# A change to a kernel

A Trainium2 kernel in raw Bass. Each change is traced through the code before it is run; then its result is given, and at the end why.

## The inputs

From the reference program:

~~~python
D_MODEL = 1024
BATCH = 1
SEQ = 1024
DEPTH = 1
EPS = 1e-6
NEG_INF = -1e30
A_HEADS = 8
A_HEAD_DIM = 64
A_WIDTH = A_HEADS * A_HEAD_DIM
DILATED_PATTERNS = ((128, 1), (512, 4), (2048, 16))
A_BLOCK = 64
REL_BUCKETS = 32
REL_MAX_DISTANCE = 1024
B_HEADS = 8
B_Q_LORA = 256
B_KV_LORA = 128
B_QK_NOPE = 64
B_QK_ROPE = 32
B_V_DIM = 64
B_WIDTH = B_HEADS * B_V_DIM
ROPE_THETA = 10000.0
B_Q_BLOCK = 128
MIX_WIDTH = A_WIDTH + B_WIDTH
IN_PROJ_WIDTH = 3 * A_WIDTH + B_Q_LORA + B_KV_LORA + B_QK_ROPE
N_GROUPS = 4
EXPERTS_PER_GROUP = 8
N_EXPERTS = N_GROUPS * EXPERTS_PER_GROUP
TOP_K_IN_GROUP = 2
EXPERT_FF = 256
MOE_BLOCK = 128
DEPTH_2 = 2
N_EVEN = (DEPTH_2 + 1) // 2
N_ODD = DEPTH_2 // 2
RET_HEADS = 4
RET_DK = 64
RET_DV = 128
RET_CHUNK = 128
ROPE_BASE = 10000.0
SB_HEADS = 8
SB_DH = 64
SB_BLOCK = 128
HG_HEADS = 4
HG_DK = 128
HG_DV = 128
HG_CHUNK = 16
LRU_WIDTH = 512
LRU_BLOCKS = 8
LRU_BW = LRU_WIDTH // LRU_BLOCKS
CONV_W = 4
LRU_C = 8.0
RET_QK = RET_HEADS * RET_DK
def setup_inputs(seed=0):
    out = dict(first_inputs(seed))
    for name, value in second_inputs(seed + 1).items():
        if name != "x":
            out[name + "_2"] = value
    return out
def setup_inputs(seed=0):
    import zlib
    import numpy as np
    out = dict(_drawn_inputs(seed))
    spreads = {}
    factors = {'b_router_group': 4.819,
     'b_router_expert': 5.334,
     'conv_b_2': 3.436,
     'lru_b_a_2': 61.721,
     'lru_b_x_2': 33.888,
     'post_norm_w_2': 2.67}
    for name, (base, spread) in spreads.items():
        noise = np.random.default_rng([zlib.crc32(name.encode()), seed]).standard_normal(out[name].shape)
        drawn = base * np.exp(spread * noise) if base else spread * noise
        out[name] = __import__('jax').numpy.asarray(drawn.astype(out[name].dtype))
    for name, factor in factors.items():
        out[name] = (out[name] * factor).astype(out[name].dtype)
    return out
~~~

## The kernel

This version passes the check below. Parts that the changes do not touch are left out, as marked.

~~~python
import math
from contextlib import ExitStack, contextmanager
import numpy as np
import concourse.bass as bass
from concourse import mybir
F32 = mybir.dt.float32
F32R = mybir.dt.float32r
U32 = mybir.dt.uint32
ALU = mybir.AluOpType
ACT = mybir.ActivationFunctionType
AX = mybir.AxisListType
P = 128
D = 1024
S = 1024
NT = S // P
# ... lines 16 to 21 left out
    def sb(self, name, shape, dt=F32):
        return self.ctx.enter_context(self.nc.sbuf_tensor(name, shape, dt))
# ... lines 24 to 31 left out
    st = Stage(nc)
# ... lines 33 to 40 left out
HI, LO = 0, 1
PARTS = ((HI, HI), (HI, LO), (LO, HI))
def product(pe, out, n, a, b, before=None):
# ... lines 44 to 49 left out
def project(nc, name, hT, nk, chunks, gain=None, also=None, ring=NT, nraw=2, beside=None, front=None):
# ... lines 51 to 64 left out
    plain = [(base[g] + j) % ring for g, ch in enumerate(chunks) for j in range(groups(ch)) if "split" not in ch]
    before_chunk = [sum(groups(c) for c in chunks[:g] if "split" not in c) for g in range(N + 1)]
    nst = [[16 * plain[:before_chunk[g] + j].count(slot(g, j)) for j in range(groups(ch))] for g, ch in enumerate(chunks)]
    def outs(x):
        per = [ch["outs"] for ch in chunks if "split" in ch for _ in range(groups(ch))]
# ... lines 70 to 74 left out
    with stage(nc) as st:
        raw = st.sb(name + "_raw", [P, nraw, nk, BANK])
        w = st.sb(name + "_w", [P, 2, 2, nk, BANK], F32R)
        cut = any("split" in ch for ch in chunks)
# ... lines 79 to 82 left out
        cuts = [sum(groups(c) for c in chunks[:g] if "split" in c) for g in range(N)]
# ... lines 84 to 98 left out
        def split_stores(eng, g):
            if "split" not in chunks[g]:
                return
            for j in range(groups(chunks[g])):
                x = cuts[g] + j
                eng.wait_ge(cut_lo, x + 1)
                for o in range(2):
                    if o == 1:
                        eng.wait_ge(copied[slot(g, j)], uses[g][j] + 1)
                    for dst, src in chunks[g]["split"](parts, x % 2, o, j):
                        eng.dma_start(dst, src).then_inc(cut_out[x % 2], 16)
        with nc.Block() as block:
            @block.sync
            def _(sp):
# ... lines 113 to 121 left out
                for g, ch in enumerate(chunks):
# ... lines 123 to 126 left out
                    if g == 0 and by_k:
                        (dst, src), = ch["load"]
                        for k in range(nk):
                            sp.dma_start(raw[:, 0, k, dst], src[:, k, :]).then_inc(k_in[k], 16)
# ... lines 131 to 133 left out
                    for dst, src in ch["load"]:
                        sp.dma_start(raw[:, g % nraw, 0:ks[g][1], dst], src).then_inc(raw_in[g % nraw], 16)
# ... lines 136 to 200 left out
            def finish_act(act, g, j):
                ch, u = chunks[g], slot(g, j)
                m, n = size(ch)
                if "split" in ch:
# ... lines 205 to 218 left out
            def finish_dve(dve, g, j):
                ch, u = chunks[g], slot(g, j)
                m, n = size(ch)
                if "split" in ch:
# ... lines 223 to 233 left out
            def buffers_free(eng, g):
                if cut and small and g == 1:
                    eng.wait_ge(small.stored, 16)
                if cut and g > 0 and "split" in chunks[g - 1] and "split" not in chunks[g]:
                    for u in range(2):
                        eng.wait_ge(cut_out[u], outs(cuts[g]))
                if g > 0 and "split" in chunks[g] and "split" not in chunks[g - 1]:
# ... lines 241 to 244 left out
            def _(act):
# ... lines 246 to 271 left out
                for u in range(2):
                    if cut:
                        act.wait_ge(cut_out[u], outs(sum(groups(c) for c in chunks if "split" in c)))
# ... lines 275 to 320 left out
def queries_to(twice, low):
    def pairs(parts, x, o, j):
        tt = slice((j % 2) * BANK, (j % 2 + 1) * BANK)
        r0 = j // 2 * P
        for b in range(2):
            hi = parts[64 * b:64 * b + 64, x, o, HI, :].bitcast(F32)
            yield twice[o, j // 2 * 2 + b].rearrange("(a d) s -> d a s", a=2)[:, :, tt], hi.unsqueeze(1).to_broadcast([64, 2, BANK])
# ... lines 328 to 335 left out
class Rows:
    def __init__(self, nc, st, name, ident, width, loads, groups, hT=None, y_psum=None, post=None,
# ... lines 338 to 345 left out
        sb = lambda n, shape=(P, ns, width), dt=F32: st.sb(name + n, list(shape), dt)
# ... lines 347 to 358 left out
        self.half = sb("_half", (P, 1))
# ... lines 360 to 389 left out
    def load(self, sp, t):
# ... lines 391 to 403 left out
        for c0, w, src in self.loads:
            sp.dma_start(self.x[:, u, c0:c0 + w], src(t)).then_inc(self.tile_in[u], 16)
        for c0, w, src in self.gate or []:
            sp.dma_start(self.gt[:, u, c0:c0 + w], src(t)).then_inc(self.tile_in[u], 16)
# ... lines 408 to 410 left out
    def pool_begin(self, pool):
        pool.memset(self.half[:, :], -0.5).then_inc(self.half_ok, 1)
        pool.wait_ge(self.half_ok, 1)
    def pool_y(self, pool, t):
        u = t % self.ns
        if self.post is not None:
# ... lines 417 to 419 left out
            pool.tensor_tensor(self.rs[:, u, 7:8], self.ms[:, u, 7:8], self.half[:, :], ALU.pow).then_inc(self.y_rs, 1)
    def pool_x(self, pool, t):
        u = t % self.ns
        if self.ng:
# ... lines 424 to 430 left out
            pool.tensor_tensor(self.rs[:, u, 0:self.ng], self.ms[:, u, 0:self.ng], self.half[:, :].to_broadcast([P, self.ng]),
                               ALU.pow).then_inc(self.rs_ok, 1)
    def act_y(self, act, t):
        if self.post is not None:
            if self.y_psum is not None:
                src, done, _ = self.y_psum
                act.wait_ge(done, t + 1)
                src = src(t)
            else:
                act.wait_ge(self.summed, t + 1)
                src = self.y[:, t % self.ns, :]
# ... lines 442 to 444 left out
            act.activation(junk, src, ACT.Square, accum_out=self.ss[:, t % self.ns, 7:8]).then_inc(self.y_sq, 1)
# ... lines 446 to 602 left out
def mix_out(nc, name, ident, hT, w_out, gain, front, back, nr=4, order=tuple(range(8))):
    with stage(nc) as st:
# ... lines 605 to 616 left out
        with nc.Block() as block:
# ... lines 618 to 648 left out
            def _(act):
                def hi(i0, i1):
# ... lines 651 to 656 left out
                hi(0, 6)
                f.act_turn(act, 0)
                hi(6, 8)
# ... lines 660 to 664 left out
            def _(dve):
                def lo(i0, i1):
# ... lines 667 to 673 left out
                lo(0, 2)
                f.dve_z(dve, 0)
                lo(2, 5)
                f.dve_turn(dve, 0)
                lo(5, 8)
# ... lines 679 to 681 left out
            def _(pe):
                def half(pe, t, n, first):
# ... lines 684 to 694 left out
                def multiply(pe, t):
# ... lines 696 to 700 left out
                    half(pe, t, 0, False)
                    half(pe, t, 1, False).then_inc(y_done, 1)
                half(pe, 0, 0, True)
                f.pe_turn(pe, 1)
                half(pe, 0, 1, False).then_inc(y_done, 1)
# ... lines 706 to 771 left out
class Latent:
    ROWS, GROUPS = 4, 20
    def __init__(self, st, A, C, scr, ident, w, lead):
        self.lead = lead
        self.A, self.C, self.scr, self.ident, self.w = A, C, scr, ident, w
        sb = lambda n, *shape: st.sb("la_" + n, [P, *shape])
# ... lines 778 to 783 left out
        self.half, self.gcol = sb("half", 1), sb("gcol", 3)
# ... lines 785 to 831 left out
    def load_kv(self, sp, part):
        kv = self.A["w_kv_up"][0].rearrange("p (h c) -> p h c", c=128)
        if part == 0:
# ... lines 835 to 837 left out
        sp.dma_start(self.wkv[part].rearrange("p (h c) -> p h c", h=8), kv[:, :, 64 * part:64 * part + 64]).then_inc(
            self.raw_in[1 + part], 16)
# ... lines 840 to 891 left out
    def gpsimd(self, pool):
# ... lines 893 to 897 left out
        pool.memset(self.half[:, :], -0.5).then_inc(self.half_ok, 1)
# ... lines 899 to 902 left out
        for dst, src in ((a, krT[0:32, :]), (b, krT[32:64, :]), (c, self.C["mla_cosT"][0:32, :]), (s_, self.C["mla_sinT"][0:32, :])):
            for q in range(4):
                pool.dma_start(dst[32 * q:32 * q + 32, :], quarter(src)[q]).then_inc(self.kr_in, 16)
        pool.wait_ge(self.half_ok, 1)
        for t in range(NT):
# ... lines 908 to 911 left out
            pool.tensor_tensor(self.rs[:, t, :], self.ms[:, t, :], self.half[:, :].to_broadcast([P, 2]), ALU.pow).then_inc(self.rs_ok, 1)
# ... lines 913 to 947 left out
    def split_parts(self, i):
        if i in (1, 3):
            part = self.wkv[i // 2]
            return [(lambda q: self.w[q][:, 2, :], part, 2)]
        out = []
        for k in range(2):
            src = self.wq[:, k, :].rearrange("p (h c) -> p h c", h=8)
            if i == 0:
                out.append((lambda q, k=k: self.w[q][:, k, :].rearrange("p (h c) -> p h c", h=8), src[:, :, 0:64], k))
                continue
            for a, c0, s0, n in ((0, 0, 64, 32), (1, 0, 80, 16), (1, 16, 64, 16)):
                out.append((lambda q, k=k, a=a, c0=c0, n=n: self.w[q][:, k, 256 * a:256 * a + 256].rearrange(
                    "p (h c) -> p h c", h=8)[:, :, c0:c0 + n], src[:, :, s0:s0 + n], k))
        return out
    def scalar(self, act, T):
# ... lines 963 to 992 left out
        if i is not None:
# ... lines 994 to 998 left out
            for dst, src, k in self.split_parts(i):
                act.activation(dst(HI), src, ACT.Copy, scale=self.gcol[:, k:k + 1]).then_inc(self.whi_ok, 1)
# ... lines 1001 to 1006 left out
    def vector(self, dve, T):
# ... lines 1008 to 1042 left out
        if i is not None:
            if i == 0:
                dve.wait_ge(self.gain_in, 32)
            for n, (dst, src, k) in enumerate(self.split_parts(i)):
                dve.wait_ge(self.whi_ok, self.splits[i] + n + 1)
                dve.scalar_tensor_tensor(out=dst(LO), in0=src, scalar=self.gcol[:, k:k + 1], in1=dst(HI).bitcast(F32),
                                         op0=ALU.mult, op1=ALU.subtract).then_inc(self.wlo_ok, 1)
def dilated_attention(nc, ident, hT, bias, qk, v_src, near, apart, stat, beside):
    q_src, ql_src, k_src = qk
# ... lines 1052 to 1055 left out
    with stage(nc) as st:
# ... lines 1057 to 1072 left out
        sps = [st.ps(f"aa_s{j}", [P, BANK]) for j in range(3)]
# ... lines 1074 to 1083 left out
        with nc.Block() as block:
# ... lines 1085 to 1146 left out
            def _(pe):
                pe.wait_ge(keys_ok, 4)
                for T in range(TT + 3):
                    if T < TT:
# ... lines 1151 to 1158 left out
                        for o in range(2):
                            s = sps[T % 3][:, o * QW:(o + 1) * QW]
# ... lines 1161 to 1192 left out
            def _(dve):
# ... lines 1194 to 1197 left out
                for T in range(TT + 3):
                    lat.vector(dve, T)
                    if T < TT:
# ... lines 1201 to 1209 left out
                        for a in range(2):
                            dve.tensor_tensor_reduce(out=sc[:, T % 2, a, :], in0=sps[T % 3][:, a * QW:(a + 1) * QW], in1=tile_bias[a][:, ::-1],
# ... lines 1212 to 1254 left out
        self.st = st.sb("mg_st", [P, NT, 2, 2, 8])
# ... lines 1256 to 1300 left out
def softmax_attention(nc, name, ident, heads, scale, q_src, k_src, v_src, out, rope, lead, merge=None):
# ... lines 1302 to 1306 left out
    with stage(nc) as st:
# ... lines 1308 to 1316 left out
        sps = [st.ps(f"{name}_s{s}", [P, S]) for s in range(2)]
# ... lines 1318 to 1327 left out
        with nc.Block() as block:
# ... lines 1329 to 1370 left out
            def _(pool):
                def split_lo(u, done, hi):
                    def lo(dst, raw, n, total):
                        pool.tensor_tensor(dst, raw, dst.bitcast(F32), ALU.subtract).then_inc(lo_ok, n)
                        done(total)
                    hi(1)
                    lo(qs[64:P, u, :], qraw[64:P, u, :], 4, 4)
                    hi(2)
# ... lines 1379 to 1381 left out
                    hi(3)
                    lo(rqs[64:P, u, :], rqraw[64:P, u, :], 2, 8)
# ... lines 1384 to 1393 left out
            def _(pe):
                def body(l, T):
                    if active(T, 0, total):
# ... lines 1397 to 1401 left out
                        for c in range(2):
                            cc = slice(c * BANK, (c + 1) * BANK)
                            pe.matmul(sps[l % 2][:, cc], qs[:, u, ii], kh[:, u, cc], start=True, stop=False)
                            pe.matmul(sps[l % 2][:, cc], qs[:, u, ii], kl[:, u, cc], start=False, stop=False)
                            mm = pe.matmul(sps[l % 2][:, cc], rqs[:, u, ii], krs[:, cc], start=False, stop=True)
# ... lines 1407 to 1432 left out
            def _(dve):
                def body(l, T):
                    if active(T, 0, total):
                        u, i = l // T8, l % T8
                        dve.wait_ge(s_done, T + 1)
                        dve.reduce_max(mx[:, l:l + 1], sps[l % 2][:, :], AX.X).then_inc(max_done, 1)
# ... lines 1439 to 1462 left out
            def _(act):
# ... lines 1464 to 1468 left out
                def body(l, T):
# ... lines 1470 to 1474 left out
                    if active(T, 0, total):
                        act.wait_ge(nm_done, T + 1)
                        reached(act, turned_b, T - 3)
                        act.activation(p[:, l % 4, :], sps[l % 2][:, :], ACT.Exp, bias=nm[:, l:l + 1], scale=scale,
                                       accum_out=rs[:, l:l + 1]).then_inc(p_done, 1)
                        n, ahead = l % T8 - 1, 9 - l % T8
                        if 0 <= n < nhi and active(T + ahead - 1, 0, total):
# ... lines 1482 to 1487 left out
def first_attention(nc, A, C, scr, ident, hT):
# ... lines 1489 to 1492 left out
    with stage(nc) as st:
        bias = Biases(st, scr["table"])
        project(nc, "pa", hT, 8, [
            dict(kind="row", width=512, load=columns(w_in, 1024, 512), dst=to_rows(scr["va"], 0, 512)),
            dict(kind="T", width=512, load=columns(w_in, 0, 512), split=queries_to(scr["q2"], scr["ql"]), outs=6),
            dict(kind="T", width=512, load=columns(w_in, 512, 512), split=keys_to(scr["k2"]), outs=4),
# ... lines 1499 to 1507 left out
    heads_of = lambda src, h0=0: lambda h: src[bass.ds(h * 64 + h0, 64), :]
    values_of = lambda src: lambda h: src[:, bass.ds(h * 64, 64)].rearrange("(t p) d -> p t d", p=P)
# ... lines 1510 to 1532 left out
def constants():
    half, exact = 16, 8
# ... lines 1535 to 1537 left out
    large = exact + (np.log(np.maximum(n, 1) / exact) / math.log(1024 / exact) * (half - exact)).astype(np.int32)
    bucket = np.where(rel > 0, half, 0) + np.where(n < exact, n, np.minimum(large, half - 1))
# ... lines 1540 to 1553 left out
    c["before"] = np.concatenate([np.triu(np.ones((P, P)), 1), np.tile(pos, (P, 1)), row_of,
                                  np.tile(S * np.arange(1.0, 17), (P, 1))], 1).astype(np.float32)
# ... lines 1556 to 1579 left out
def route(nc, ident, hT, A, C, gates, idx, over, weights):
    with stage(nc) as st:
# ... lines 1582 to 1614 left out
        with nc.Block() as block:
# ... lines 1616 to 1660 left out
            def _(dve):
# ... lines 1662 to 1688 left out
                def pick(src, mx, pm, eq, pri, hot):
                    step(dve.reduce_max(mx[:, :], src[:, :, :], AX.X))
                    step(dve.tensor_tensor(eq[:, :, :], src[:, :, :], mx[:, :].unsqueeze(2).to_broadcast(E8), ALU.is_equal))
# ... lines 1692 to 1784 left out
def experts(nc, ident, xn, A, hT, idx, y, over, weights):
    raw, wd, xg, gu_in, wd_in = weights.raw, weights.wd, weights.xg, weights.gu_in, weights.wd_in
    store = hT[:, :, :, :].rearrange("p a k s -> p (a k s)")
    def split(b, part):
        o = (b % 2) * 8192 + part * 4096
        return store[:, o:o + 4096].rearrange("p (k g n) -> p k g n", k=8, g=2)
    with stage(nc) as st:
# ... lines 1792 to 1817 left out
        with nc.Block() as block:
# ... lines 1819 to 1870 left out
            def _(pe):
                for s in range(BLOCKS + 2):
# ... lines 1873 to 1888 left out
                    if 0 <= b < BLOCKS:
# ... lines 1890 to 1893 left out
                        product(pe, gu[b % 2][:, :], 8, lambda p, k: xT[:, b % 2, p, k, :],
                                lambda q, k: split(b, q)[:, k, :, :].rearrange("p g n -> p (g n)")).then_inc(gu_ok, 1)
# ... lines 1896 to 1931 left out
            def _(act):
                for s in range(BLOCKS + 2):
# ... lines 1934 to 1939 left out
                    if s < BLOCKS:
# ... lines 1941 to 1943 left out
                        for g in range(2):
                            act.activation(split(s, HI)[:, :, g, :], raw[:, s % NW, g, :].rearrange("p (k n) -> p k n", k=8),
# ... lines 1946 to 1966 left out
            def _(dve):
                for s in range(BLOCKS + 2):
                    if s < BLOCKS:
                        for g in range(2):
                            dve.wait_ge(w_hi, 2 * s + g + 1)
                            dve.tensor_tensor(split(s, LO)[:, :, g, :], raw[:, s % NW, g, :].rearrange("p (k n) -> p k n", k=8),
                                              split(s, HI)[:, :, g, :].bitcast(F32), ALU.subtract).then_inc(w_lo, 1)
# ... lines 1974 to 2018 left out
def retention(nc, ident, rows_in, C, out):
# ... lines 2020 to 2022 left out
    with stage(nc) as st:
# ... lines 2024 to 2036 left out
        sps = [st.ps(f"re_s{i}", [P, BANK]) for i in range(2)]
        ops = [st.ps(f"re_o{i}", [P, BANK]) for i in range(2)]
        kv = st.ps("re_kv", [P, BANK])
        consts_in, m1, rotated, decayed, turned, T_ok, s_ok, sc_ok, o_ok, kv_ok, state_ok, ob_ok = (
            st.sem("re_" + n) for n in ("consts", "m1", "rotated", "decayed", "turned", "T_ok", "s_ok", "sc_ok", "o_ok", "kv_ok",
# ... lines 2042 to 2044 left out
        with nc.Block() as block:
# ... lines 2046 to 2076 left out
            def _(pe):
                for s in range(NT + 1):
# ... lines 2079 to 2112 left out
                    if s < NT:
# ... lines 2114 to 2117 left out
                        for h in range(RH):
                            p0, j = 64 * (h % 2), h // 2
                            mm = pe.matmul(sps[h % 2][:, j * P:(j + 1) * P], qkT[p0:p0 + 64, u, 2 + j, :], qkT[p0:p0 + 64, u, j, :],
                                           start=True, stop=True)
                        mm.then_inc(s_ok, 1)
            @block.vector
            def _(dve):
# ... lines 2125 to 2134 left out
                for s in range(NT + 1):
# ... lines 2136 to 2154 left out
                    if s < NT:
                        u = s % 2
                        dve.wait_ge(s_ok, s + 1)
                        for q in range(2):
                            dve.tensor_tensor(by_parity(sc[:, u, :], q), sps[q][:, 0:2 * P].rearrange("p (j n) -> p j n", j=2),
# ... lines 2160 to 2174 left out
def stick_breaking(nc, ident, heads, qkT_in, v_in_d, C, out):
# ... lines 2176 to 2178 left out
    with stage(nc) as st:
# ... lines 2180 to 2191 left out
        sps = [st.ps(f"sb_s{s}", [P, S]) for s in range(2)]
# ... lines 2193 to 2204 left out
        with nc.Block() as block:
# ... lines 2206 to 2240 left out
            def _(pe):
                pe.wait_ge(far_ok, 2)
                def body(l, T):
                    if active(T, 0, total):
# ... lines 2245 to 2248 left out
                        for c0 in range(0, widths[i], BANK):
                            cc = slice(c0, min(widths[i], c0 + BANK))
                            last = cc.stop == widths[i]
                            pe.matmul(sps[l % 2][:, cc], qs[:, u, i * P:(i + 1) * P], kh[:, u, cc], start=True, stop=False)
                            mm = pe.matmul(sps[l % 2][:, cc], qs[:, u, i * P:(i + 1) * P], kl[:, u, cc], start=False, stop=not last)
                            if last:
                                mm = pe.matmul(sps[l % 2][:, i * P:(i + 1) * P], eye[:, :], far[:, :], start=False, stop=True)
# ... lines 2256 to 2286 left out
            def _(act):
# ... lines 2288 to 2292 left out
                def body(l, T):
                    if active(T, 0, total):
# ... lines 2295 to 2297 left out
                        act.activation(be[:, l % 4, 0:n], sps[l % 2][:, 0:n], ACT.Sigmoid, scale=0.125).then_inc(be_ok, 1)
                        act.wait_ge(be_ok, T + 1)
                        act.activation(sps[l % 2][:, 0:n], sps[l % 2][:, 0:n], ACT.Sigmoid, scale=-0.125).then_inc(om_ok, 1)
# ... lines 2301 to 2315 left out
            def _(dve):
# ... lines 2317 to 2327 left out
                def body(l, T):
# ... lines 2329 to 2334 left out
                    if active(T, 0, total):
                        n = widths[l % T8]
                        dve.wait_ge(om_ok, T + 1)
                        reached(dve, w_ok, T - 1)
                        dve.tensor_tensor_scan(pr[:, l % 2, S - n:S][:, ::-1], sps[l % 2][:, 0:n][:, ::-1], ones[:, 0:n], 1.0,
                                               ALU.mult, ALU.mult).then_inc(pr_ok, 1)
                        if l % T8 == 4 and active(T + 4, 0, total):
                            split_lo(1 - l // T8, T + 4 + 8)
                    if active(T, 4, total):
                        m = (l - 4) % TURN
                        u, i = m // T8, m % T8
                        reached(dve, pv_done, T - 3)
                        if i == 0:
                            dve.wait_ge(stored[u], T - 4 - 8 * u + 16)
                        dve.tensor_copy(o[:, u, i, :], ops[m % 2][:, 0:DV]).then_inc(o_done, 1)
                tiles(dve, total, 8, 4, body)
            @block.gpsimd
            def _(pool):
                def body(l, T):
                    if active(T, 0, total):
                        n = widths[l % T8]
                        pool.wait_ge(be_ok, T + 1)
                        pool.wait_ge(pr_ok, T + 1)
                        reached(pool, turned_b, T - 3)
                        pool.tensor_tensor(w[:, l % 4, 0:n], be[:, l % 4, 0:n], pr[:, l % 2, S - n + 1:S + 1],
                                           ALU.mult).then_inc(w_ok, 1)
                tiles(pool, total, 8, 0, body)
HH = 4
LEVELS = [64, 32, 16, 8, 4, 2, 1]
def hgrn2(nc, ident, fT_in, v_in, C, out, beside):
    NL = len(LEVELS)
    HB = P // 2
    UC = NT // 2
    U = UC * P
    NU = HH * 2
    NG_ = HH * NT
    LEVELS_OF = ((0,), (1, 2), (3, 4), (5, 6))
    with stage(nc) as st:
        q = st.sb("hg_q", [P, 2, S])
# ... lines 2374 to 2383 stand in the diff
        sT = st.sb("hg_sT", [P, 2, HB])
        cross = st.sb("hg_cross", [P, 2, HB])
        vt, vb = st.sb("hg_vt", [P, 2, NT, P]), st.sb("hg_vb", [P, 2, NT, P])
        kr = st.sb("hg_kr", [P, 2, P])
        state = st.sb("hg_state", [P, 2, P])
        ob = st.sb("hg_ob", [P, 2, NT, P])
        sps = [st.ps(f"hg_s{i}", [P, BANK]) for i in range(2)]
        tps, ops, kvs = st.ps("hg_t", [P, BANK]), st.ps("hg_o", [P, BANK]), st.ps("hg_kv", [P, BANK])
        lf, bm = st.ps("hg_lf", [P, U]), st.ps("hg_bm", [P, U])
        xps = st.ps("hg_x", [P, BANK])
        lru = beside(st)
        f_in = [st.sem(f"hg_f_in{u}") for u in range(2)]
        qv_in = [st.sem(f"hg_qv_in{u}") for u in range(2)]
        stored = [st.sem(f"hg_stored{u}") for u in range(2)]
        (consts_in, ones_ok, k_ok, az_ok, ez_ok, ln_ok, lf_ok, b_ok, df_ok, ex_ok, qk_ok, dl_ok, eb_ok, el_ok, qb_ok, kb_ok,
         s_ok, ms_ok, sT_ok, cross_ok, halves_ok, bm_ok, turned, kr_ok, o_ok, kv_ok, state_ok, ob_ok, state0) = (
            st.sem("hg_" + n) for n in ("consts", "ones_ok", "k_ok", "az_ok", "ez_ok", "ln_ok", "lf_ok", "b_ok", "df_ok", "ex_ok",
                                        "qk_ok", "dl_ok", "eb_ok", "el_ok", "qb_ok", "kb_ok", "s_ok", "ms_ok", "sT_ok", "cross_ok", "halves_ok", "bm_ok", "turned",
                                        "kr_ok", "o_ok", "kv_ok", "state_ok", "ob_ok", "state0"))
        def split(x, m):
            return x.rearrange("p (n h m) -> p n h m", h=2, m=m)
        def of_unit(buf, n):
            return buf[:, (n // 2) % 2, (n % 2) * U:(n % 2 + 1) * U]
        def chunk(G):
            return G // UC, G // NT, G % NT, slice(G % UC * P, (G % UC + 1) * P)
        def schedule(step, prep):
            for part in range(4):
                prep(0, part)
# ... lines 2412 to 2420 stand in the diff
                def load_f(h):
                    u = h % 2
                    if h >= 2:
                        sp.wait_ge(lf_ok, 2 * (h - 1))
                        sp.wait_ge(k_ok, h - 1)
                    sp.dma_start(f[:, u, :], fT_in[512 + h * P:512 + (h + 1) * P, :]).then_inc(f_in[u], 16)
                def load_qv(h):
                    u = h % 2
                    if h >= 2:
                        sp.wait_ge(o_ok, NT * (h - 1))
                        sp.wait_ge(kv_ok, NT * (h - 1))
                        sp.wait_ge(qb_ok, 2 * (h - 1))
                    sp.dma_start(q[:, u, :], fT_in[h * P:(h + 1) * P, :]).then_inc(qv_in[u], 16)
                    vr = v_in[:, h * P:(h + 1) * P].rearrange("(t p) d -> p t d", p=P)
                    sp.dma_start(vv[:, u, :, :], vr).then_inc(qv_in[u], 16)
                    sp.dma_start(vt[0:HB, u, :, :], vr[0:HB]).then_inc(qv_in[u], 16)
                    sp.dma_start(vb[HB:P, u, :, :], vr[HB:P]).then_inc(qv_in[u], 16)
                load_f(0)
                load_qv(0)
                sp.dma_start(mask[:, :, :], C["levels"]).then_inc(consts_in, 16)
                load_f(1)
                load_qv(1)
                lru.load(sp)
                for h in range(HH):
                    if h + 2 < HH:
                        load_f(h + 2)
                        load_qv(h + 2)
                    sp.wait_ge(ob_ok, NT * (h + 1))
                    sp.dma_start(out[:, h * P:(h + 1) * P].rearrange("(t p) d -> p t d", p=P), ob[:, h % 2, :, :]).then_inc(stored[h % 2], 16)
                sp.wait_ge(stored[0], 32)
                sp.wait_ge(stored[1], 32)
            @block.scalar
            def _(act):
                def logs(h, part):
                    fh = f[:, h % 2, :]
                    if part == 0:
                        act.wait_ge(f_in[h % 2], 16 * (h // 2 + 1))
                        if h >= 2:
                            act.wait_ge(s_ok, NT * (h - 1))
                            act.wait_ge(qk_ok, 4 * NL * (h - 1))
                            act.wait_ge(kb_ok, 2 * (h - 1))
                        k_of = kk[:, 2 * h % 4:2 * h % 4 + 2, :].rearrange("p a n -> p (a n)")
                        act.activation(k_of, fh, ACT.Sigmoid, scale=-1.0).then_inc(k_ok, 1)
                    elif part == 1:
                        if h >= 1:
                            act.wait_ge(ln_ok, h)
                        act.activation(az[:, :], fh, ACT.Abs).then_inc(az_ok, 1)
                        act.wait_ge(az_ok, h + 1)
                        act.activation(ez[:, :], az[:, :], ACT.Exp, scale=-1.0).then_inc(ez_ok, 1)
                    else:
                        act.wait_ge(ez_ok, h + 1)
                        if h >= 1:
                            act.wait_ge(lf_ok, 2 * h)
                        act.activation(ln[:, :], ez[:, :], ACT.Ln, bias=1.0).then_inc(ln_ok, 1)
                def prep(n, part):
                    if part == 0:
                        act.wait_ge(b_ok, UC * (n + 1))
                        if n >= 1:
                            act.wait_ge(dl_ok, n)
                        act.activation(bm[:, :], b[:, :], ACT.Copy).then_inc(bm_ok, 1)
                    for l in LEVELS_OF[part]:
                        g = n * NL + l
                        act.wait_ge(df_ok, 2 * (g + 1))
                        if g >= 2:
                            act.wait_ge(qk_ok, 2 * (g - 1))
                        act.activation(ex[:, g % 2, :], df[:, g % 2, :], ACT.Exp).then_inc(ex_ok, 1)
                    if part == 3:
                        act.wait_ge(b_ok, UC * (n + 1))
                        if n >= 2:
                            act.wait_ge(state_ok, UC * (n - 1))
                            act.wait_ge(qb_ok, n - 1)
                        act.activation(eb[:, n % 2, :], b[:, :], ACT.Exp).then_inc(eb_ok, 1)
                        act.wait_ge(dl_ok, n + 1)
                        if n >= 1:
                            act.wait_ge(kb_ok, n)
                        act.activation(el[:, :], dl[:, :], ACT.Exp).then_inc(el_ok, 1)
                def step(G):
                    if G < NG_:
                        act.wait_ge(s_ok, G + 1)
                        if G >= 2:
                            act.wait_ge(o_ok, G - 1)
                        act.activation(cross[0:HB, G % 2, :], xps[0:HB, 0:HB], ACT.Copy).then_inc(cross_ok, 1)
                        act.wait_ge(turned, G + 1)
                        if G >= 2:
                            act.wait_ge(kv_ok, G - 1)
                        act.activation(kr[:, G % 2, :], tps[:, 0:P], ACT.Copy).then_inc(kr_ok, 1)
                    if G >= 1:
                        _, h, c, _ = chunk(G - 1)
                        if c == 0 and h >= 2:
                            act.wait_ge(stored[h % 2], 16 * (h // 2))
                        act.wait_ge(o_ok, G)
# ... lines 2512 to 2520 stand in the diff
            def _(pool):
                def prep(n, part):
# ... lines 2523 to 2535 stand in the diff
                            pool.wait_ge(o_ok, UC * (n - 1))
                            pool.wait_ge(turned, UC * (n - 1))
                        pool.wait_ge(eb_ok, n + 1)
                        pool.tensor_tensor(qb[:, n % 2, :], of_unit(q, n), eb[:, n % 2, :], ALU.mult).then_inc(qb_ok, 1)
                        pool.wait_ge(el_ok, n + 1)
                        pool.tensor_tensor(kb[:, n % 2, :], kk[:, n % 4, :], el[:, :], ALU.mult).then_inc(kb_ok, 1)
                pool.memset(vt[HB:P, :, :, :], 0.0).then_inc(halves_ok, 1)
                pool.wait_ge(halves_ok, 1)
                pool.memset(vb[0:HB, :, :, :], 0.0).then_inc(halves_ok, 1)
                pool.wait_ge(halves_ok, 2)
                pool.memset(cross[HB:P, :, :], 0.0).then_inc(halves_ok, 1)
                pool.wait_ge(halves_ok, 3)
                schedule(lambda G: None, prep)
                for t in range(4):
                    lru.lo(pool, t)
            @block.vector
            def _(dve):
                dve.memset(ones[:, :], 1.0).then_inc(ones_ok, 1)
                dve.wait_ge(ones_ok, 1)
                def prep(n, part):
                    if part == 0:
                        dve.wait_ge(ln_ok, n // 2 + 1)
                        dve.scalar_tensor_tensor(out=lf[:, :], in0=of_unit(f, n), scalar=0.0,
                                                 in1=ln[:, n % 2 * U:(n % 2 + 1) * U], op0=ALU.min,
                                                 op1=ALU.subtract).then_inc(lf_ok, 1)
                        dve.wait_ge(lf_ok, n + 1)
                        if n >= 1:
                            dve.wait_ge(eb_ok, n)
                        for c in range(UC):
                            cc = slice(c * P, (c + 1) * P)
                            dve.tensor_tensor_scan(b[:, cc], ones[:, :], lf[:, cc], 0.0, ALU.mult, ALU.add).then_inc(b_ok, 1)
                        dve.wait_ge(b_ok, UC * (n + 1))
                        dve.wait_ge(bm_ok, n + 1)
                    for l in LEVELS_OF[part]:
                        g, m = n * NL + l, LEVELS[l]
                        if g >= 2:
                            dve.wait_ge(ex_ok, g - 1)
                        bv, dv = split(b[:, :], m), split(df[:, g % 2, :], m)
                        mid = split(bm[:, :], m)[:, :, 0, m - 1:m].to_broadcast([P, U // (2 * m), m])
                        dve.tensor_tensor(dv[:, :, 0, :], mid, bv[:, :, 0, :], ALU.subtract).then_inc(df_ok, 1)
                        dve.tensor_tensor(dv[:, :, 1, :], bv[:, :, 1, :], mid, ALU.subtract).then_inc(df_ok, 1)
                    if part == 3:
                        bc = b[:, :].rearrange("p (n m) -> p n m", m=P)
                        last = bm[:, :].rearrange("p (n m) -> p n m", m=P)[:, :, P - 1:P].to_broadcast([P, UC, P])
                        if n >= 1:
                            dve.wait_ge(el_ok, n)
                        dve.tensor_tensor(dl[:, :].rearrange("p (n m) -> p n m", m=P), last, bc,
                                          ALU.subtract).then_inc(dl_ok, 1)
                def step(G):
                    if G == 0:
                        dve.wait_ge(consts_in, 16)
                    if G < NG_:
                        dve.wait_ge(s_ok, G + 1)
                        dve.tensor_tensor(ms[:, G % 2, :, :].rearrange("p l n -> p (l n)"), sps[G % 2][:, 0:NL * HB],
                                          mask[:, :, :].rearrange("p l n -> p (l n)"), ALU.mult).then_inc(ms_ok, 1)
                        dve.wait_ge(ms_ok, G + 1)
                        if G >= 2:
                            dve.wait_ge(o_ok, G - 1)
                        dve.reduce_sum(sT[:, G % 2, :], ms[:, G % 2, :, :].rearrange("p l n -> p n l"), AX.X).then_inc(sT_ok, 1)
                    if G >= 1:
                        n, h, c, cc = chunk(G - 1)
                        dve.wait_ge(kv_ok, G)
                        if c == 0:
                            dve.wait_ge(state0, h + 1)
                        if G >= 2:
                            dve.wait_ge(state_ok, G - 1)
                            dve.wait_ge(o_ok, G - 1)
                        dve.wait_ge(eb_ok, n + 1)
                        dve.scalar_tensor_tensor(out=state[:, (c + 1) % 2, :], in0=state[:, c % 2, :],
                                                 scalar=eb[:, n % 2, cc.stop - 1:cc.stop], in1=kvs[:, 0:P],
                                                 op0=ALU.mult, op1=ALU.add).then_inc(state_ok, 1)
                    if G % NT == 0 and G < NG_:
                        if G:
                            dve.wait_ge(state_ok, G)
                        dve.memset(state[:, 0, :], 0.0).then_inc(state0, 1)
                schedule(step, prep)
            @block.tensor
            def _(pe):
                for G in range(NG_ + 1):
                    if G < NG_:
                        n, h, c, cc = chunk(G)
                        if G % UC == 0:
                            pe.wait_ge(qk_ok, 2 * NL * (n + 1))
                            pe.wait_ge(kb_ok, n + 1)
                            pe.wait_ge(qb_ok, n + 1)
                        if G >= 2:
                            pe.wait_ge(ms_ok, G - 1)
# ... lines 2623 to 2636 stand in the diff
                    if G >= 1:
                        n, h, c, cc = chunk(G - 1)
                        pe.wait_ge(kr_ok, G)
                        if G >= 2:
                            pe.wait_ge(state_ok, G - 1)
                        pe.matmul(kvs[:, 0:P], kr[:, (G - 1) % 2, :], vv[:, h % 2, c, :], start=True, stop=True).then_inc(kv_ok, 1)
                        if c == 0:
                            pe.wait_ge(state0, h + 1)
                        if G >= 2:
                            pe.wait_ge(ob_ok, G - 1)
                        pe.matmul(ops[:, 0:P], qb[:, n % 2, cc], state[:, c % 2, :], start=True, stop=False, skip_group_check=True)
                        pe.wait_ge(sT_ok, G)
                        pe.wait_ge(cross_ok, G)
                        if G == 1:
                            pe.wait_ge(halves_ok, 3)
                        u = (G - 1) % 2
                        pe.matmul(ops[0:HB, 0:P], sT[:, u, :], vt[:, h % 2, c, :], start=False, stop=True, skip_group_check=True)
                        pe.matmul(ops[HB:P, 0:P], sT[:, u, :], vb[:, h % 2, c, :], start=False, stop=False, skip_group_check=True)
                        pe.matmul(ops[HB:P, 0:P], cross[:, u, :], vv[:, h % 2, c, :], start=False, stop=True,
                                  skip_group_check=True).then_inc(o_ok, 1)
class Lru:
    NTI = 4
    def __init__(self, nc, st, A, src, out, landed):
        self.A, self.src, self.out, self.landed = A, src, out, landed
        n4 = self.NTI
        sb = lambda n, *shape: st.sb("lr_" + n, [P, *shape])
        self.x, self.gt = sb("x", 2, S + 4), sb("gt", S)
        self.cv, self.xc, self.r, self.ig, self.a, self.sg, self.o = (sb(n, S) for n in ("cv", "xc", "r", "ig", "a", "sg", "o"))
        self.wa, self.wx = sb("wa", n4, P), sb("wx", n4, P)
        self.cw, self.cb = sb("cw", n4, 4), sb("cb", n4)
        self.ba, self.bx, self.lam = sb("ba", n4), sb("bx", n4), sb("lam", n4)
        self.sm = [sb(f"sm{i}", n4) for i in range(13)]
        self.pa, self.px = st.ps("lr_pa", [P, BANK]), st.ps("lr_px", [P, BANK])
        (self.consts_in, self.cleared, self.e_ok, self.d, self.conv, self.mm, self.r_ok, self.ig_ok, self.u1_ok, self.c8_ok, self.a_ok,
         self.th_ok, self.m2_ok, self.mu_ok, self.sg_ok, self.gs_ok, self.pads, self.wab_in, self.hg_ok, self.g_in, self.kept) = (
            st.sem("lr_" + n) for n in ("consts", "cleared", "e_ok", "step", "conv", "mm", "r_ok", "ig_ok", "u1_ok", "c8_ok", "a_ok", "th_ok",
                                        "m2_ok", "mu_ok", "sg_ok", "gs_ok", "pads", "wab_in", "hg_ok", "g_in", "kept"))
        self.x_in = [st.sem(f"lr_x_in{u}") for u in range(2)]
        self.steps = 0
    def load_x(self, sp, t):
# ... lines 2677 to 2680 left out
        sp.dma_start(self.x[:, t % 2, 4:S + 4], self.src[t * P:(t + 1) * P, :]).then_inc(self.x_in[t % 2], 16)
    def load_gate(self, sp, t):
# ... lines 2683 to 2686 left out
        sp.dma_start(self.gt[:, :], self.src[512 + t * P:512 + (t + 1) * P, :]).then_inc(self.g_in, 16)
# ... lines 2688 to 2763 left out
    def vector(self, dve, g, j):
# ... lines 2765 to 2794 left out
        if j == 0:
# ... lines 2796 to 2799 left out
            src = [self.x[:, u, 1 + i:1 + i + S] for i in range(4)]
            dve.tensor_scalar(cv, src[0], self.cw[:, t, 0:1], self.cb[:, t:t + 1], ALU.mult, ALU.add).then_inc(self.conv, 1)
            for i, (o, z) in enumerate(((xc, cv), (cv, xc), (xc, cv)), 1):
                dve.wait_ge(self.conv, 4 * t + i)
                dve.scalar_tensor_tensor(out=o, in0=src[i], scalar=self.cw[:, t, i:i + 1], in1=z, op0=ALU.mult,
# ... lines 2805 to 2825 left out
class LruParts:
    def __init__(self, st, src, hT):
        self.src, self.hT = src, hT
        self.raw_in, self.hi_ok, self.lo_ok = (st.sem("lp_" + n) for n in ("raw_in", "hi_ok", "lo_ok"))
    def load(self, sp):
        sp.dma_start(self.hT[:, LO, 4:8, :].bitcast(F32), self.src.rearrange("(t p) s -> p t s", p=P)).then_inc(self.raw_in, 16)
    def hi(self, act, t):
        act.wait_ge(self.raw_in, 16)
        act.activation(self.hT[:, HI, 4 + t, :], self.hT[:, LO, 4 + t, :].bitcast(F32), ACT.Copy).then_inc(self.hi_ok, 1)
    def lo(self, pool, t):
# ... lines 2836 to 2897 left out
~~~

## The check

Each version is built for the chip and then run in the instruction-level simulator with its race detector on. The run must end, and the outputs must be finite and agree with the reference within bounds. A version can fail by a data race, a semaphore race, a deadlock, NaN or inf, wrong values, a read of memory that it has not written, or a refusal by the build. The simulator fills memory that was never written with NaN and refuses most reads of bytes that still belong to an earlier tile. The race detector takes semaphore waits and drains, with what follows from them, as order. Queue order serves between TensorE's matmuls and transposes, except in the row-tile case below; on another engine it does not order a compute instruction's write after an earlier compute instruction's read, whatever the distance. It also counts as data races, when nothing orders them, two engines on one PSUM bank and 32-partition quadrant, reads included; two matmuls from different row tiles of one tiling mode into one bank and quadrant; and two Pool instructions in which different Q7 cores both read or both write the same 16 partitions, the cores being counted from each operand's start partition. A wait on an engine's compute instruction covers its earlier compute instructions. Most reads of SBUF or PSUM bytes last written under another tensor's name are refused, padding included.

## Change 1, to the kernel above

~~~diff
--- before.py
+++ after.py
@@ -2374,10 +2374,11 @@
         f = st.sb("hg_f", [P, 2, S])
         vv = st.sb("hg_v", [P, 2, NT, P])
         kk = st.sb("hg_k", [P, 4, U])
-        az, ez, ln = (st.sb("hg_" + n, [P, S]) for n in ("az", "ez", "ln"))
+        az, ln = (st.sb("hg_" + n, [P, S]) for n in ("az", "ln"))
+        ez = az
         b, dl, el = (st.sb("hg_" + n, [P, U]) for n in ("b", "dl", "el"))
         df, ex, eb, qb, kb = (st.sb("hg_" + n, [P, 2, U]) for n in ("df", "ex", "eb", "qb", "kb"))
-        qk = st.sb("hg_qk", [P, 2, NL, U])
+        qk = st.sb("hg_qk", [P, 3, NL, U])
         ones = st.sb("hg_ones", [P, P])
         mask = st.sb("hg_mask", [P, NL, HB])
         ms = st.sb("hg_ms", [P, 2, NL, HB])
@@ -2412,9 +2413,18 @@
             prep(1, 0)
             for G in range(NG_ + 1):
                 step(G)
-                n, part = (G + 1) // UC + 1, (G + 1) % UC
-                if G + 1 >= 1 and n < NU:
-                    prep(n, part)
+                for n, part in ahead(G):
+                    if n < NU:
+                        prep(n, part)
+        def ahead(G):
+            if G < 6:
+                return (((1, 1),), ((1, 2),), ((1, 3),), ((2, 0), (2, 1)), ((2, 2),), ((2, 3), (3, 0)))[G]
+            return (((G + 7) // UC, (G + 7) % UC),)
+        def logs_at(G):
+            if G < 3:
+                return [(1, G)]
+            h, i = G // NT, G % NT
+            return [(h + 2, 1)] if i == 6 else [(h + 2, 2)] if i == 7 else [(h + 1, 0)] if i == 0 else []
         with nc.Block() as block:
             @block.sync
             def _(sp):
@@ -2512,9 +2522,10 @@
                         act.activation(ob[:, h % 2, c, :], ops[:, 0:P], ACT.Copy).then_inc(ob_ok, 1)
                     if 12 <= G < 16:
                         lru.hi(act, G - 12)
-                    if G % NT < 3 and G // NT + 1 < HH:
-                        logs(G // NT + 1, G % NT)
-                for part in range(3):
+                    for h, part in logs_at(G):
+                        if h < HH:
+                            logs(h, part)
+                for part in (1, 2, 0):
                     logs(0, part)
                 schedule(step, prep)
             @block.gpsimd
@@ -2523,13 +2534,13 @@
                     if part == 0:
                         pool.wait_ge(qv_in[n // 2 % 2], 64 * (n // 4 + 1))
                         pool.wait_ge(k_ok, n // 2 + 1)
-                        if n >= 2:
-                            pool.wait_ge(s_ok, UC * (n - 1))
+                        if n >= 3:
+                            pool.wait_ge(s_ok, UC * (n - 2))
                     for l in LEVELS_OF[part]:
                         g, m = n * NL + l, LEVELS[l]
                         pool.wait_ge(ex_ok, g + 1)
                         for half, src in enumerate((kk[:, n % 4, :], of_unit(q, n))):
-                            pool.tensor_tensor(split(qk[:, n % 2, l, :], m)[:, :, half, :], split(src, m)[:, :, half, :],
+                            pool.tensor_tensor(split(qk[:, n % 3, l, :], m)[:, :, half, :], split(src, m)[:, :, half, :],
                                                split(ex[:, g % 2, :], m)[:, :, half, :], ALU.mult).then_inc(qk_ok, 1)
                     if part == 3:
                         if n >= 2:
@@ -2623,14 +2634,14 @@
                         lo, hi = slice(cc.start, cc.start + HB), slice(cc.start + HB, cc.stop)
                         for l in range(1, NL):
                             for b0, half in ((0, lo), (HB, hi)):
-                                pe.matmul(sps[G % 2][b0:b0 + HB, (l - 1) * HB:l * HB], qk[:, n % 2, l, half], qk[:, n % 2, l, half],
+                                pe.matmul(sps[G % 2][b0:b0 + HB, (l - 1) * HB:l * HB], qk[:, n % 3, l, half], qk[:, n % 3, l, half],
                                           start=True, stop=True, skip_group_check=True)
                         for b0, half in ((0, lo), (HB, hi)):
                             pe.matmul(sps[G % 2][b0:b0 + HB, (NL - 1) * HB:NL * HB], kk[:, n % 4, half],
                                       q[:, h % 2, c * P + b0:c * P + b0 + HB], start=True, stop=True, skip_group_check=True)
                         if G >= 1:
                             pe.wait_ge(cross_ok, G)
-                        pe.matmul(xps[0:HB, 0:HB], qk[:, n % 2, 0, lo], qk[:, n % 2, 0, hi], start=True, stop=True).then_inc(s_ok, 1)
+                        pe.matmul(xps[0:HB, 0:HB], qk[:, n % 3, 0, lo], qk[:, n % 3, 0, hi], start=True, stop=True).then_inc(s_ok, 1)
                         if G >= 1:
                             pe.wait_ge(kr_ok, G)
                         pe.transpose(tps[:, 0:P], kb[:, n % 2, cc], ident[:, :]).then_inc(turned, 1)
~~~

### Trace

1. The diff, hunk by hunk.
   - Allocation: `ez` loses its own `[P, S]` tensor and becomes a name for `az`. `qk` grows from 2 to 3 slots of `[NL, U]`.
   - `schedule`: `ahead(G)` replaces the old `(n, part)` arithmetic, and `logs_at(G)` is new.
   - Act: the `logs` trips come from `logs_at(G)`, and the opening order for head 0 becomes `(1, 2, 0)`.
   - Pool: the `s_ok` wait becomes `n >= 3`, value `UC * (n - 2)`. The `qk` slot is `n % 3`.
   - PE: three `qk` operand reads move to `n % 3`.

2. Space. `ez` gives back 4 KiB and `qk` adds 7*512*4 = 14 KiB, so the net growth is 10 KiB.
   - The stage's own tensors: q, f, vv, kk, az+ln 40; b, dl, el 6; five doubles 20; qk 42; ones, mask, ms, sT, cross 6.75; vt+vb 16; kr+state 2; ob 8. The sum is 140.75 KiB.
   - `hT` at `[P, 2, 8, S]` would add 64 KiB, giving 204.75 KiB or 209,664 bytes, and an identity would add 512 bytes.
   - The Trainium skill's SBUF page gives about 208 KiB usable, or 212,992 bytes. Other outer tensors are not printed. No refusal follows from what is shown.

3. `ahead`, by hand. G=0: (1,1); 1: (1,2); 2: (1,3); 3: (2,0),(2,1); 4: (2,2); 5: (2,3),(3,0); 6: (13//4, 13%4) = (3,1); 7: (3,2); 8: (3,3); 9: (4,0). The last useful trip is G=24: (7,3). Every unit gets parts 0 to 3 once, in order, and unit n ends at G = 4n-4 from n=3 on, before PE needs it at G = 4n.

4. Does the earlier part 3 ask for something not yet produced?
   - Act's `act.wait_ge(state_ok, UC * (n - 1))` for n=3 needs 8. DVE `step(8)` raises `state_ok` to 8 before its own `prep(3, 3)`.
   - Pool's `pool.wait_ge(o_ok, UC * (n - 1))` also needs 8. PE reaches that in trip G=8, whose scores need only unit 2, prepared at G=5.
   - `eb[:, 1]` was last read for unit 1 at chunk 7, the eighth `state_ok`. The counts meet exactly and no cycle appears.

5. `qk` with three slots. Unit 3 overwrites unit 0's slot and waits for `s_ok` >= 4, the fourth chunk of unit 0. Unit 7 overwrites unit 4's slot and waits for 20, which is chunks 0 to 19. The increment sits on the last matmul that reads `qk`, and the skill states that matmuls complete in program order. PE waits for `qk_ok` >= 2*7*(n+1), so reader and writer agree on `n % 3`.

6. `ez = az`, in place. Exp reads and writes the buffer after `act.wait_ge(az_ok, h + 1)`. Ln waits for `ez_ok`. The next Abs waits for `ln_ok >= h`, which covers Ln's read. The buffer is safe on one engine, and the fp32 shapes are equal.

7. `logs_at`, by hand. G=0,1,2 give (1,0),(1,1),(1,2). G=6: (2,1); 7: (2,2); 8: (2,0). G=14: (3,1); 15: (3,2); 16: (3,0). Later heads are filtered.
   - Ln of head 2 at G=7 needs `lf_ok` >= 4. DVE did `prep(3, 0)` at G=5, so it arrives.
   - Sigmoid of head 2 at G=8 needs `s_ok` >= 8, `qk_ok` >= 28 and `kb_ok` >= 2, all covering units 0 and 1. Pool's `prep(4, 0)` needs `k_ok` >= 3, met at G=8. No deadlock here.

8. What waits did part 0 carry for the others? Under `if part == 0:` stands `act.wait_ge(f_in[h % 2], 16 * (h // 2 + 1))`. Part 1 has only `if h >= 1: act.wait_ge(ln_ok, h)` before `act.activation(az[:, :], fh, ACT.Abs)`, and part 2 waits only for `ez_ok` and `lf_ok`. With order 0, 1, 2 the `f_in` wait stood ahead of Abs on the same queue.

9. Head 0 under the new order. Act's first call is `logs(0, 1)`. Since h=0, no wait is issued at all, and Abs reads `f[:, 0, :]`. SP's first call is `load_f(0)`, also without a wait, whose `dma_start` writes those 4 KiB per partition and signals `f_in[0]`. Act waits for that semaphore only in part 0, two activations later. Could another wait cover it? Everything printed between Act's definitions and `for part in (1, 2, 0):` is function bodies, and the block start cannot order work that begins inside it. The read and the DMA's write are therefore unordered. The DMA page of the skill says that only the full completion count means the data has landed, with a fixed cost near 2 µs.

10. The same fault at heads 2 and 3. Abs of head 2 runs at G=6, while `f_in[0] >= 32` is awaited only at G=8. `load_f(2)` waits for `lf_ok` >= 2 and `k_ok` >= 1 and then rewrites `f[:, 0, :]`. Its order against Abs of head 2 is open again. Abs of head 3 at G=14 has the same gap against `f_in[1]`.
    - DVE is exposed as well: `scalar_tensor_tensor` reads `of_unit(f, 0)` after only `ln_ok` >= 1, and Act's Ln no longer carries the load's completion.

11. Which form shows first? The unordered DMA write and Act read exist on every schedule. In time, Abs would probably run before the bytes land, so the bytes are unwritten or belong to an earlier stage, and a memory check could speak instead. SP has nothing ahead of its first `dma_start`, and Act probably loads a table first, so the write would likely be in flight when Abs reads.

12. Weighing. The buffer rings, the new `ahead` and the in-place `ez` hold by the lines quoted. The reordered `logs(0, ...)` drops the load wait in front of Abs, which is certain to be met at the opening of the stage. The forecast is a data race on `f` between `load_f(0)` and the Abs activation. A stale or unwritten read of the same bytes is the nearest alternative, with wrong values further behind.

Verdict before the run: it fails with a data race (chance of passing: 4 in 100).

### Result

The version read memory that it had not written, or went out of bounds.

~~~text
RuntimeError: Attempt to read data for sbuf tensor hg_f (id: 251) accessed memory that's potentially conflicting with
  - pg_raw (line 23, 
~~~

## Trying a fix

Steps 9 and 10 found it. The unguarded Abs reads `hg_f` (id 251) in bytes still held by `pg_raw`; line 23 is the return in `sb`, and the message is cut there. Part 1 must await `f_in`; the guard there also serves heads 2 and 3.

~~~diff
--- before.py
+++ after.py
@@ -2473,4 +2473,5 @@
                         act.activation(k_of, fh, ACT.Sigmoid, scale=-1.0).then_inc(k_ok, 1)
                     elif part == 1:
+                        act.wait_ge(f_in[h % 2], 16 * (h // 2 + 1))
                         if h >= 1:
                             act.wait_ge(ln_ok, h)
~~~

Abs now follows the load for every head, and `ln_ok` carries that order to DVE's read of `f`. Part 0 keeps its wait, which head 1 needs. The new waits cannot block: `load_f(2)` needs only `lf_ok` 2 and `k_ok` 1, both due before G=6, and `load_f(3)` follows chunk 7's output, well before G=14. The remaining risk is a hidden fault in the new `ahead` schedule, whose counts all meet by hand. Chance of passing: 90 in 100.

The patched version passed the check.

The pass confirms that ordering Abs after its load removes the refusal and that the counts of `ahead`, `logs_at`, the three `qk` slots and the in-place `ez` hold together in the simulator; it was not run on a chip. No hunk was tested alone. The patch cures the fault and keeps every part of the change. For head 1 the new wait only repeats part 0's; for heads 0, 2 and 3 it is the wait that orders Abs after its load.

## Why change 1 failed

The check's text gives the rule: most reads of SBUF or PSUM bytes last written under another tensor's name are refused. Before the change, Act's queue met part 0's `f_in` wait ahead of Abs for every head.

A chip's result could be harmed: as step 9 says, only the full count means that the data has landed, so Abs could read the earlier stage's bytes and give a wrong forget-gate logarithm.

The trace in hindsight. Steps 8 and 9 found the missing wait. Step 12 went wrong in ranking: it put "a data race on `f`" first because the two accesses are unordered on every schedule. Step 11 had already written that "Abs would probably run before the bytes land" and that "a memory check could speak instead", then turned back on the guess that the DMA's write would be in flight. Act's queue is given no wait by `logs(0, 1)` before Abs, and the check refuses most reads of bytes still under another name. Those facts left a refused read open beside the race. The supposed table load is printed nowhere in the kernel, and its time was not compared with the DMA's.

Step 10's gap at heads 2 and 3 is real, and the patched version closes it with the same line. Step 2's total of 140.75 KiB recounts correctly. Step 1 miscounts the PE hunk: four `qk` operand reads, in two matmul calls, move to `n % 3`, not three; nothing later rests on that count.

To carry over. When branches of a helper are called in a new order, list the waits each branch inherited from the one that used to run before it. If the lost wait guards the first fill of memory that an earlier tensor used, and the read can run before the fill lands, a refused read of the earlier tensor's bytes may be reported in place of a race.
